# A change to a kernel

A Trainium2 kernel in raw Bass. Each change is traced through the code before it is run; then its result is given, and at the end why.

## The inputs

From the reference program:

~~~python
D_MODEL = 1024
BATCH = 1
SEQ = 1024
DEPTH = 2
GRID_W = 64
CTX_LEN = 256
EPS = 1e-6
Q_BLOCK = 128
ROPE_THETA = 10000.0
F32 = jnp.float32
POOL_WINDOWS = (2, 4, 8, 16)
POOL_GROUP = D_MODEL // 8
POOL_WIDTH = POOL_GROUP * len(POOL_WINDOWS)
DIFF_HEADS = 4
DIFF_HEAD_DIM = 64
DIFF_V_DIM = 2 * DIFF_HEAD_DIM
DIFF_QK_WIDTH = DIFF_HEADS * 2 * DIFF_HEAD_DIM
DIFF_WIDTH = DIFF_HEADS * DIFF_V_DIM
AB_IN_WIDTH = POOL_WIDTH + 2 * DIFF_QK_WIDTH + DIFF_WIDTH
AB_OUT_WIDTH = POOL_WIDTH + DIFF_WIDTH
MLA_HEADS = 16
MLA_NOPE = 64
MLA_ROPE = 32
MLA_QK = MLA_NOPE + MLA_ROPE
MLA_V = 64
MLA_Q_RANK = 384
MLA_KV_RANK = 256
FFN_HIDDEN = -(-(8 * D_MODEL) // (3 * 256)) * 256
N_AB = (DEPTH + 1) // 2
N_MLA = DEPTH // 2
kernel_name = "hybrid_pool_diffattn_mla_prefix_dit"
~~~

The reference program's inputs, by name, type and shape:

~~~text
x: float32 [1, 1024, 1024]
c: float32 [1, 1024]
ctx: float32 [1, 256, 1024]
c_ctx: float32 [1024]
mod_w: float32 [2, 1024, 6144]
mod_b: float32 [2, 6144]
norm_mix_g: float32 [2, 1024]
norm_ffn_g: float32 [2, 1024]
ffn_w_gate: float32 [2, 1024, 2816]
ffn_w_up: float32 [2, 1024, 2816]
ffn_w_down: float32 [2, 2816, 1024]
ab_w_in: float32 [1, 1024, 2048]
ab_w_out: float32 [1, 1024, 1024]
pool_w: float32 [1, 4, 128, 128]
pool_scale: float32 [1, 512]
diff_q_norm_g: float32 [1, 64]
diff_k_norm_g: float32 [1, 64]
diff_lam_q1: float32 [1, 64]
diff_lam_k1: float32 [1, 64]
diff_lam_q2: float32 [1, 64]
diff_lam_k2: float32 [1, 64]
diff_subln_g: float32 [1, 128]
mla_w_dq: float32 [1, 1024, 384]
mla_q_lat_g: float32 [1, 384]
mla_w_uq: float32 [1, 384, 1536]
mla_w_dkv: float32 [1, 1024, 288]
mla_kv_lat_g: float32 [1, 256]
mla_w_ukv: float32 [1, 256, 2048]
mla_q_norm_g: float32 [1, 96]
mla_k_norm_g: float32 [1, 96]
mla_w_out: float32 [1, 1024, 1024]
~~~

## The kernel

This version passes the check below. Parts that the changes do not touch are left out, as marked.

~~~python
from contextlib import ExitStack
import numpy as np
import concourse.bass as bass
from concourse import mybir
F32 = mybir.dt.float32
F32R = mybir.dt.float32r
ALU = mybir.AluOpType
ACT = mybir.ActivationFunctionType
AX = mybir.AxisListType
D = 1024
KT = D // 128
LAT, CTX = 1024, 256
T = LAT + CTX
DEPTH = 2
# ... lines 15 to 18 left out
HEADS1, NOPE, ROPE, VD1 = 16, 64, 32, 64
QK1 = NOPE + ROPE
Q_RANK, KV_RANK = 384, 256
# ... lines 22 to 26 left out
BANK = 512
CHUNKS = ((0, 512), (512, 512), (1024, 256))
RANGES = ((0, LAT, 0), (LAT, T, 1))
TT = T // 128
QT = LAT // 128
# ... lines 32 to 41 left out
class Piece:
    def __init__(self, stream, slots, iters):
        self.slots, self.iters, self.n0, self.uses0 = slots, iters, stream.n, list(stream.uses)
        stream.n += len(slots) * iters
        for s in slots:
            stream.uses[s] += iters
    def number(self, i, j):
        return i * len(self.slots) + (self.n0 + j)
    def filled(self, i, j):
        s = self.slots[j]
        return i * (16 * self.slots.count(s)) + 16 * (self.uses0[s] + self.slots[:j].count(s) + 1)
# ... lines 53 to 55 left out
RING = 3
class Env:
    def __init__(self, nc, dram):
        self.nc, self.dram = nc, dram
        self.live, self.clearing = [], []
    def sbuf(self, ctx):
        return lambda name, shape, dt: ctx.enter_context(self.nc.sbuf_tensor(name, shape, dt))
# ... lines 63 to 66 left out
        def sem(name):
            self.live.append(self.nc.alloc_semaphore(name=name))
            return self.live[-1]
# ... lines 70 to 73 left out
def each(eng, n):
    return eng.Fori(0, n)
def load_block(e, sp, p, i, j, src):
    sp.wait_ge(e.split_done, p.number(i, j) + 1)
    s = p.slots[j]
    sp.dma_start(e.raw[:, s, 0:src.shape[1]], src).then_inc(e.raw_full[s], 16)
def settle_pool(e):
    e.nc.gpsimd.tensor_tensor(e.spare[:, 0:1], e.ident[:, 0:1], e.ident[:, 0:1], ALU.mult)
def settle_pe(e, col):
    e.nc.tensor.matmul(e.ps[:, col:col + 1], e.ident[:], e.ident[:, 0:1], start=True, stop=True)
def split_block(e, pool, p, i, j, n):
    nc, s, num = e.nc, p.slots[j], p.number(i, j)
    pool.wait_ge(e.raw_full[s], p.filled(i, j))
    pool.wait_ge(e.w_used, num + 1)
    settle_pool(e)
    nc.gpsimd.tensor_scalar(e.whi[:, s, 0:n], e.raw[:, s, 0:n], 1.0, None, ALU.mult).then_inc(e.split_hi, 1)
    pool.wait_ge(e.split_hi, num + 1)
    nc.gpsimd.tensor_tensor(e.wlo[:, s, 0:n], e.raw[:, s, 0:n], e.whi[:, s, 0:n].bitcast(F32),
                            ALU.subtract).then_inc(e.split_done, 1)
def block_ready(e, pe, p, i, j):
    pe.wait_ge(e.split_done, p.number(i, j) + 1 + RING)
def block_used(e, eng, p, i, j):
    eng.wait_ge(e.w_used, p.number(i, j) + 1 + RING)
def free_at_start(eng, counts):
    for s, n in counts:
        eng.sem_inc(s, n)
# ... lines 100 to 107 left out
def weight_pairs(e, s, m, acts, kt=KT):
    w = lambda buf, k: buf[:, s, k * m:(k + 1) * m]
    return [(w(e.whi, k), w(e.wlo, k), *acts(k)) for k in range(kt)]
def modulation(e, mod_w):
    nc = e.nc
    with ExitStack() as ctx:
        sb, sem = e.phase(ctx)
# ... lines 115 to 123 left out
        iters = DEPTH * 12 // 3
# ... lines 125 to 218 left out
def norm(e, name, src, groups, width, gain, shift, hi, lo, ranges, load=None):
    nc = e.nc
    n_tok = ranges[-1][1]
    tt = n_tok // 128
    G = len(groups)
    order = [(g, k) for g, ks in enumerate(groups) for k in ks]
    nt = len(order)
    with ExitStack() as ctx:
        sb, sem = e.phase(ctx)
        sq = sb(f"{name}_sq", [128, 2, n_tok], F32)
        acc = sb(f"{name}_acc", [128, 2, n_tok], F32)
        rms = sb(f"{name}_rms", [128, G * tt], F32)
        rstd = sb(f"{name}_rstd", [128, G * tt], F32)
        tmp = sb(f"{name}_tmp", [128, 2, n_tok], F32)
        s = {x: sem(f"{name}_{x}") for x in ("in", "sq", "acc", "sum", "rms", "rstd", "bc", "tmp", "hi", "lo")}
        with nc.Block() as block:
# ... lines 235 to 240 left out
            def _(act):
# ... lines 242 to 248 left out
                nc.scalar.activation(rms[:], e.ps[:, 7 * BANK:7 * BANK + G * tt], ACT.Sqrt,
                                     bias=e.eps[:, 0:1], scale=1.0 / width).then_inc(s["rms"], 1)
# ... lines 251 to 319 left out
def project0(e, stream, ahi, alo):
    nc = e.nc
    S = e.scratch
    p = Piece(stream, [0, 1, 2, 3], HEADS0)
    with ExitStack() as ctx:
        sb, sem = e.phase(ctx)
        e.rings(ctx)
        cos, sin = sb("cos0", [128, LAT], F32), sb("sin0", [128, LAT], F32)
        sq = sb("p0_sq", [128, T], F32)
        xg = sb("p0_xg", [128, 2, T], F32)
        xs = sb("p0_xs", [128, 2, LAT], F32)
        rot = sb("p0_rot", [128, 2, T], F32)
        qh = sb("p0_hi", [128, 1, T], F32R)
        ql = sb("p0_lo", [128, 1, T], F32R)
        vt = sb("p0_vt", [128, T], F32)
        vs = sb("p0_vs", [128, TT, 2, VD0], F32R)
        rms = sb("p0_rms", [128, 2 * TT], F32)
        rstd = sb("p0_rstd", [128, 2 * TT], F32)
# ... lines 338 to 341 left out
        ST, TR = 6 * BANK, 7 * BANK
        with nc.Block() as block:
# ... lines 344 to 355 left out
            def _(pool):
                def rotate(i, j):
                    pool.wait_ge(s["out"], i * 12 + 3 * j + 3 + 3)
                    pool.wait_ge(s["lo"], i * 2 + j + 1)
                    nc.gpsimd.tensor_tensor(rot[:, j, 0:LAT], xg[:, j, 0:LAT], cos[:], ALU.mult).then_inc(s["mul"], 1)
                    nc.gpsimd.tensor_scalar(rot[:, j, LAT:T], xg[:, j, LAT:T], 1.0, None, ALU.mult).then_inc(s["mul"], 1)
                    pool.wait_ge(s[f"xs{j}"], i * 64 + 64)
                    nc.gpsimd.tensor_tensor(xs[:, j, :], xs[:, j, :], sin[:], ALU.mult).then_inc(s["mul"], 1)
                    pool.wait_ge(s["mul"], i * 6 + 3 * j + 3)
                    nc.gpsimd.tensor_tensor(rot[:, j, 0:LAT], rot[:, j, 0:LAT], xs[:, j, :], ALU.add).then_inc(s["rot"], 1)
# ... lines 366 to 373 left out
            def _(act):
# ... lines 375 to 390 left out
                def root(i, j):
                    act.wait_ge(s["sum"], i * 2 + j + 2)
                    act.wait_ge(s["rstd"], i * 2 + j + 1)
                    nc.scalar.activation(rms[:], e.ps[:, ST:ST + 2 * TT], ACT.Sqrt, bias=e.eps[:, 0:1],
                                         scale=1.0 / HD0).then_inc(s["rms"], 1)
# ... lines 396 to 399 left out
                def high(i, j):
                    act.wait_ge(s["nrm"], i * 2 + j + 2)
                    act.wait_ge(s["st"], i * 128 + 64 * j + 1)
                    nc.scalar.activation(qh[:, 0, :], rot[:, j, :], ACT.Copy).then_inc(s["hi"], 1)
                def store(i, j):
                    act.wait_ge(s["lo"], i * 2 + j + 3)
                    dst = S["q0"] if j == 0 else S["k0"]
                    for m in range(2):
                        for x, buf in enumerate((qh, ql)):
                            act.dma_start(dst[bass.ds(i * 4 + (2 * m + x), 1), :, :].rearrange("o p t -> p (o t)"),
                                          buf[64 * m:64 * m + 64, 0, :].bitcast(F32)).then_inc(s["st"], 16)
# ... lines 411 to 437 left out
            def _(pe):
# ... lines 439 to 445 left out
                def sums(i, j):
                    pe.wait_ge(s["out"], i * 12 + 3 * j + 3 + 3)
                    pe.wait_ge(s["rms"], i * 2 + j + 1)
                    for t in range(TT):
                        last = nc.tensor.matmul(e.ps[:, ST + 2 * t:ST + 2 * t + 2], sq[:, t * 128:(t + 1) * 128],
                                                e.sel[:, 0:2], start=True, stop=True)
                    last.then_inc(s["sum"], 1)
                def spread(i, j):
                    pe.wait_ge(s["rstd"], i * 2 + j + 2)
                    pe.wait_ge(s["nrm"], i * 2 + j + 1)
                    for t in range(TT):
                        last = nc.tensor.transpose(
                            e.ps[:, 3 * BANK + t * 128:3 * BANK + (t + 1) * 128],
                            wide[:, t * 128:(t + 1) * 128],
                            e.ident[:])
                    last.then_inc(s["bc"], 1)
# ... lines 462 to 478 left out
            def _(dve):
                def recip(i, j):
                    dve.wait_ge(s["rms"], i * 2 + j + 2)
                    nc.vector.reciprocal(rstd[:], rms[:]).then_inc(s["rec"], 1)
                    dve.wait_ge(s["rec"], i * 2 + j + 1)
                    dve.wait_ge(s["bc"], i * 2 + j + 1)
                    nc.vector.tensor_copy(wide[:].rearrange("p (m d) -> p m d", d=HD0),
                                          rstd[:].rearrange("p (m o) -> p m o", o=1).broadcast_to([128, 2 * TT, HD0]))\
                      .then_inc(s["rstd"], 1)
                def normed(i, j):
                    dve.wait_ge(s["bc"], i * 2 + j + 2)
                    dve.wait_ge(s["rot"], i * 2 + j + 3)
                    nc.vector.tensor_tensor(rot[:, j, :], rot[:, j, :], e.ps[:, 3 * BANK:3 * BANK + T],
                                            ALU.mult).then_inc(s["nrm"], 1)
                def low(i, j):
                    dve.wait_ge(s["hi"], i * 2 + j + 1)
                    nc.vector.tensor_tensor(ql[:, 0, :], rot[:, j, :], qh[:, 0, :].bitcast(F32),
                                            ALU.subtract).then_inc(s["lo"], 1)
# ... lines 497 to 519 left out
def attention0(e, ot):
    nc, S = e.nc, e.scratch
    NQ, NK = 10, 22
    with ExitStack() as ctx:
        sb, sem = e.phase(ctx)
        qs = sb("a0_q", [128, 2, 2, T], F32R)
        ks = sb("a0_k", [128, 2, 2, 2, T], F32R)
        vs = sb("a0_v", [128, 2, TT, 2, VD0], F32R)
# ... lines 528 to 542 left out
        def unit(k):
            u, kk = KEYS0[k % NK]
            first = {0: 0, 1: 4, 2: 8}[u]
            return u, kk, list(range(first, first + (4 if u < 2 else 2)))
        with nc.Block() as block:
# ... lines 548 to 566 left out
            def walk(step):
                for h in range(HEADS0):
                    for n, (q, keys) in enumerate(SLOTS0):
                        step(h, q, [NK * h + k for k in keys if NK * h + k >= 0])
                for q, keys in TAIL0:
                    step(HEADS0 - 1, None, [NK * (HEADS0 - 1) + k for k in keys])
            @block.tensor
            def _(pe):
# ... lines 575 to 588 left out
                def turn(k):
# ... lines 590 to 618 left out
                def step(h, q, keys):
                    first = [] if q is None else [score(h, q, m, c) for m in range(2) for c in range(3) if q < 8 or c == 2]
# ... lines 621 to 653 left out
            def _(act):
                def step(h, q, keys):
# ... lines 656 to 669 left out
                    for m in range(2):
# ... lines 671 to 673 left out
                        dst = probs(q, a, b) if m == 0 else p1[:, at % 2, a:b]
                        x = (2 * at + m) % 4
                        nc.scalar.activation(dst, e.ps[:, m * 3 * BANK + a:m * 3 * BANK + b], ACT.Exp,
                                             bias=nb[:, x:x + 1], accum_out=rs[:, x:x + 1]).then_inc(s["exp"], 1)
# ... lines 678 to 703 left out
def pool_mixer(e, ahi, alo):
    nc, S = e.nc, e.scratch
    segs = ((PAD, 0, LAT), (3 * PAD + LAT, LAT, CTX))
    W = LAT + CTX + 4 * PAD
    G = len(WINDOWS)
    with ExitStack() as ctx:
        sb, sem = e.phase(ctx)
# ... lines 711 to 716 left out
        with nc.Block() as block:
# ... lines 718 to 729 left out
            def low(dve, g):
                for c, (a, w) in enumerate(CHUNKS):
                    dve.wait_ge(s["hi"], 3 * g + c + 1)
                    x = VEC["pool_scale"][0] + g
                    nc.vector.scalar_tensor_tensor(alo[:, g, a:a + w], e.ps[:, (g % 2) * 3 * BANK + a:(g % 2) * 3 * BANK + a + w],
                                                   e.vec[:, x:x + 1], ahi[:, g, a:a + w].bitcast(F32),
                                                   ALU.mult, ALU.subtract).then_inc(s["lo"], 1)
            @block.vector
            def _(dve):
                dve.wait_ge(s["in"], 16 * (2 + 2 * G))
                sums = 0
                for g, w in enumerate(WINDOWS):
                    src, m = u[:, g, :], 1
# ... lines 743 to 745 left out
                    while m < w:
                        dst = (wa, wb)[m.bit_length() % 2]
# ... lines 748 to 753 left out
                        src, m = dst, 2 * m
# ... lines 755 to 761 left out
                    dve.wait_ge(s["sum"], sums)
# ... lines 763 to 779 left out
            def _(act):
                for g in range(G):
                    x = VEC["pool_scale"][0] + g
                    for c, (a, w) in enumerate(CHUNKS):
                        act.wait_ge(s["y"], 3 * g + c + 1)
                        nc.scalar.activation(ahi[:, g, a:a + w], e.ps[:, (g % 2) * 3 * BANK + a:(g % 2) * 3 * BANK + a + w],
                                             ACT.Copy, scale=e.vec[:, x:x + 1]).then_inc(s["hi"], 1)
def mix_out(e, name, stream, h, acts, n_tok, w_dram, layer, load_h=None):
# ... lines 788 to 791 left out
    with ExitStack() as ctx:
        sb, sem = e.phase(ctx)
        e.rings(ctx)
        s = {x: sem(f"{name}_{x}") for x in ("h", "chunk", "out")}
        with nc.Block() as block:
# ... lines 797 to 811 left out
            def _(pe):
                with each(pe, p.iters) as i:
                    for j in range(4):
                        block_ready(e, pe, p, i, j)
                        for c, (a, w) in enumerate(chunks):
                            pe.wait_ge(s["out"], i * 4 * n + j * n + c + 1)
                            last = products(nc, e.ps[:, a:a + w], weight_pairs(e, j, 128, lambda k: acts(k, a, w)))
                            last.then_inc(s["chunk"] if c < n - 1 else e.w_used, 1)
            @block.vector
            def _(dve):
                if load_h:
                    dve.wait_ge(s["h"], 16 * KT)
                with each(dve, p.iters) as i:
                    for j in range(4):
                        for c, (a, w) in enumerate(chunks):
                            if c < n - 1:
                                dve.wait_ge(s["chunk"], i * 4 * (n - 1) + j * (n - 1) + c + 1)
# ... lines 829 to 837 left out
def ffn(e, name, stream, h, ahi, alo, n_tok, w_dram, layer):
# ... lines 839 to 842 left out
    first = Piece(stream, [0, 1, 2, 0], 1)
    mid = Piece(stream, [1, 2, 0, 1, 2, 0], pairs - 1)
    end = Piece(stream, [1, 2], 1)
    with ExitStack() as ctx:
        sb, sem = e.phase(ctx)
# ... lines 848 to 852 left out
        s = {x: sem(f"{name}_{x}") for x in ("gate", "silu", "up", "prod", "hi", "lo", "down", "out")}
        NB = KT * n
        with nc.Block() as block:
            @block.sync
            def _(sp):
                e.clear_old(sp)
                free_at_start(sp, [(s["silu"], n), (s["prod"], n), (s["out"], 2), (s["down"], 1)])
                def load(p, i, j, at):
                    load_block(e, sp, p, i, j, w_dram[bass.ds(at, 1), :, :].rearrange("o p f -> p (o f)"))
# ... lines 862 to 911 left out
            def done(eng, p, i, j, at, c, which):
                if c < n - 1:
                    eng.wait_ge(s[which], at * (n - 1) + c + 1)
# ... lines 915 to 917 left out
            def _(act):
                def tile(p, i, jg, at, t):
# ... lines 920 to 923 left out
                    for c, (a, w) in enumerate(chunks):
# ... lines 925 to 927 left out
                        nc.scalar.activation(hh[:, t, a:a + w], hm[:, a:a + w], ACT.Copy).then_inc(s["hi"], 1)
# ... lines 929 to 965 left out
def latents1(e, stream, ahi, alo, cq, ck, kx, ksq, cos, sin):
    nc = e.nc
    p = Piece(stream, [0, 1, 2, 0, 1, 2], 1)
    R = slice(NOPE, QK1)
    with ExitStack() as ctx:
        sb, sem = e.phase(ctx)
        e.rings(ctx, 3)
        xs = sb("l1_swapped", [128, LAT], F32)
        s = {x: sem("l1_" + x) for x in ("tab", "chunk", "out", "xs", "mul")}
        jobs = [(j, c) for j in range(6) for c in range(2 if j < 3 else 3)]
        with nc.Block() as block:
            @block.sync
            def _(sp):
                e.clear_old(sp)
                sp.dma_start(cos[R, :], e.dram["cos1"]).then_inc(s["tab"], 16)
                sp.dma_start(sin[R, :], e.dram["sin1"]).then_inc(s["tab"], 16)
                for j in range(6):
                    load_block(e, sp, p, 0, j, e.dram["w_down1"][j, :, :])
                sp.wait_ge(s["out"], len(jobs))
                for a, b in ((64, 80), (80, 64)):
                    sp.dma_start(xs[a:a + 16, :], kx[b:b + 16, 0:LAT]).then_inc(s["xs"], 16)
            @block.gpsimd
            def _(pool):
                for j in range(6):
                    split_block(e, pool, p, 0, j, 1024)
                pool.wait_ge(s["tab"], 32)
                pool.wait_ge(s["xs"], 32)
                nc.gpsimd.tensor_tensor(kx[R, 0:LAT], kx[R, 0:LAT], cos[R, :], ALU.mult).then_inc(s["mul"], 1)
                nc.gpsimd.tensor_tensor(xs[R, :], xs[R, :], sin[R, :], ALU.mult).then_inc(s["mul"], 1)
                pool.wait_ge(s["mul"], 2)
                nc.gpsimd.tensor_tensor(kx[R, 0:LAT], kx[R, 0:LAT], xs[R, :], ALU.add).then_inc(s["mul"], 1)
                pool.wait_ge(s["mul"], 3)
            @block.tensor
            def _(pe):
                for n, (j, c) in enumerate(jobs):
                    a, w = CHUNKS[c]
                    if c == 0:
                        block_ready(e, pe, p, 0, j)
                    if n >= 6:
                        pe.wait_ge(s["out"], n - 5)
                    last = products(nc, e.ps[:, (n % 6) * BANK:(n % 6) * BANK + w],
                                    weight_pairs(e, p.slots[j], 128, lambda k: (ahi[:, k, a:a + w], alo[:, k, a:a + w])))
                    last.then_inc(s["chunk"] if c < (1 if j < 3 else 2) else e.w_used, 1)
            @block.scalar
            def _(act):
                chunks = 0
                a0, _b0 = VEC["k_g1"]
                for n, (j, c) in enumerate(jobs):
                    a, w = CHUNKS[c]
                    if c < (1 if j < 3 else 2):
                        chunks += 1
                        act.wait_ge(s["chunk"], chunks)
                    else:
                        block_used(e, act, p, 0, j)
                    o = e.ps[:, (n % 6) * BANK:(n % 6) * BANK + w]
                    if j < 3:
                        ins = nc.scalar.activation(cq[:, j, a:a + w], o, ACT.Copy)
                    elif j < 5:
                        ins = nc.scalar.activation(ck[:, j - 3, a:a + w], o, ACT.Copy)
                    else:
                        nc.scalar.activation(ksq[R, a:a + w], o[R, :], ACT.Square)
# ... lines 1027 to 1051 stand in the diff
        with nc.Block() as block:
# ... lines 1053 to 1185 stand in the diff
                    act.wait_ge(s["turn"], h * 2 + c + 3)
                    nc.scalar.activation(vs[:, t0:t0 + n, 0, :], e.ps[:, TR:TR + n * 64].rearrange("p (t v) -> p t v", v=64),
                                         ACT.Copy).then_inc(s["vhi"], 1)
                def store(h, j):
                    act.wait_ge(s["lo"], h * 2 + j + 3)
                    st, dst, bufs = ((s["stq"], S["q1"], (qh, ql)), (s["stk"], S["k1"], (kh, kl)))[j]
# ... lines 1192 to 1201 stand in the diff
            @block.vector
# ... lines 1203 to 1221 stand in the diff
                    t0, n = VCH[c]
# ... lines 1223 to 1241 stand in the diff
        sb, sem = e.phase(ctx)
        qs = sb("a1_q", [128, 2, 2, LAT], F32R)
        ks = sb("a1_k", [128, 2, 2, T], F32R)
        vs = sb("a1_v", [128, 2, TT, 3 * VD1], F32R)
        p = sb("a1_p", [128, 2, LAT], F32)
        ph, pl = sb("a1_ph", [128, 2, LAT], F32R), sb("a1_pl", [128, 2, LAT], F32R)
        raw, rec, whole = sb("a1_raw", [128, LAT], F32), sb("a1_recip", [64, LAT], F32), sb("a1_whole", [128, LAT], F32)
        top, neg = sb("a1_top", [128, QT, 3], F32), sb("a1_negmax", [128, QT], F32R)
        ident = sb("a1_ident", [128, 128], F32R)
        s = {x: sem("a1_" + x) for x in ("qk0", "qk1", "v0", "v1", "rows", "aux", "auxr", "neg", "st", "exp", "pl",
                                         "pv", "raw", "rec", "whole", "ohi", "out")}
        OB, XB = 4 * BANK, 6 * BANK
        KS, MAXES = TT, 20
        AUX = MAXES + 2
        UNITS = {1: range(0, 3), 2: range(3, 6), 3: range(6, 9), 4: range(9, 12), 5: range(12, 15), 6: range(15, 18),
                 7: range(18, 20), 8: range(20, 22)}
        def unit(u):
            return (u // 2, u % 2) if u < 16 else (2 * (u - 16), 2)
        def walk(eng, step):
            def head(h, par, tiles, more=True):
                for kk in range(KS):
                    step(h, par, tiles, kk, more)
            head(0, 0, (0, None))
            with each(eng, HEADS1 // 2 - 1) as i:
                head(i * 2 + 1, 1, (i, i))
                head(i * 2 + 2, 0, (i + 1, i))
            head(HEADS1 - 1, 1, (HEADS1 // 2 - 1,) * 2, False)
        with nc.Block() as block:
            @block.sync
            def _(sp):
                e.clear_old(sp)
                free_at_start(sp, [(s["auxr"], 2), (s["exp"], 8), (s["pv"], 2), (s["raw"], 1),
                                   (s["whole"], 1), (s["ohi"], 1), (s["out"], 1), (s["neg"], 1)])
                def load(h, par, first):
                    if not first:
                        sp.wait_ge(s["st"], h * 2 * KS - 2 * KS)
                    for x in range(2):
                        sp.dma_start(qs[0:QK1, par, x, :].bitcast(F32), S["q1"][bass.ds(h * 2 + x, 1), :, :]
                                     .rearrange("o p t -> p (o t)")).then_inc(s[f"qk{par}"], 16)
                        sp.dma_start(ks[0:QK1, par, x, :].bitcast(F32), S["k1"][bass.ds(h * 2 + x, 1), :, :]
                                     .rearrange("o p t -> p (o t)")).then_inc(s[f"qk{par}"], 16)
                    if not first:
                        sp.wait_ge(s["pv"], h * KS - KS + 2)
                    sp.dma_start(vs[:, par, :, :].rearrange("p t v -> p (t v)").bitcast(F32),
                                 S["v1"][bass.ds(h, 1), :, :].rearrange("o p f -> p (o f)")).then_inc(s[f"v{par}"], 16)
                load(0, 0, True)
# ... lines 1288 to 1357 left out
            def _(dve):
                def read_aux(g, par, u):
                    bank = XB + (u % 2) * BANK
                    dve.wait_ge(s["aux"], g * AUX + u + 1)
                    if u >= MAXES:
                        x = u - MAXES
                        nc.vector.tensor_copy(qs[QK1:QK1 + 1, par, 0, x * BANK:(x + 1) * BANK],
                                              e.ps[QK1:QK1 + 1, bank:bank + BANK]).then_inc(s["auxr"], 1)
# ... lines 1366 to 1387 left out
                def recip(g, x):
                    if x == 0:
                        dve.wait_ge(s["raw"], g + 2)
                        dve.wait_ge(s["whole"], g + 1)
                    nc.vector.reciprocal(rec[:, x * 128:(x + 1) * 128], raw[64:128, x * 128:(x + 1) * 128]).then_inc(s["rec"], 1)
                def divide(g, par):
                    dve.wait_ge(s["rec"], g * QT + QT)
# ... lines 1395 to 1397 left out
                def low(g, par, tile):
                    dve.wait_ge(s["ohi"], g + 2)
                    nc.vector.tensor_tensor(place(ol, par, tile), whole[64 * par:64 * par + 64, :],
                                            place(oh, par, tile).bitcast(F32), ALU.subtract).then_inc(s["out"], 1)
                zeros = p[:].rearrange("p x t -> p (x t)")[QK1:QK1 + 1, :]
                nc.vector.memset(zeros, 0.0).then_inc(s["rows"], 1)
                nc.vector.tensor_copy(ident[:], e.ident[:]).then_inc(s["rows"], 1)
                dve.wait_ge(s["rows"], 2)
                for par in range(2):
                    nc.vector.tensor_scalar(ks[QK1:QK1 + 1, par, 0, :], zeros[:, 0:T], 1.0, None, ALU.add).then_inc(s["rows"], 1)
                    nc.vector.tensor_copy(ks[QK1:QK1 + 1, par, 1, :], zeros[:, 0:T]).then_inc(s["rows"], 1)
                    nc.vector.tensor_copy(qs[QK1:QK1 + 1, par, 1, :], zeros[:, 0:LAT]).then_inc(s["rows"], 1)
# ... lines 1410 to 1416 left out
                dve.wait_ge(s["out"], HEADS1 + 1)
            @block.scalar
            def _(act):
# ... lines 1420 to 1433 left out
                def copy_out(g):
                    act.wait_ge(s["pv"], g * KS + KS + 2)
                    act.wait_ge(s["whole"], g + 1)
                    nc.scalar.activation(raw[:, :], e.ps[:, OB:OB + LAT], ACT.Copy).then_inc(s["raw"], 1)
                def high(g, par, tile):
                    act.wait_ge(s["whole"], g + 2)
                    nc.scalar.activation(place(oh, par, tile), whole[64 * par:64 * par + 64, :], ACT.Copy).then_inc(s["ohi"], 1)
# ... lines 1441 to 1453 left out
def program(nc, dram, out):
    e = Env(nc, dram)
    stream = Stream()
    top = ExitStack()
    with top:
        sb = e.sbuf(top)
        def sem(name):
            return top.enter_context(nc.semaphore(name))
        e.scratch = {n: nc.dram_tensor("scratch_" + n, shape, dt, kind="Internal").ap() for n, shape, dt in (
# ... lines 1463 to 1466 left out
        e.ps = top.enter_context(nc.psum_tensor("ps", [128, 8 * BANK], F32))
        e.vec, e.ident, e.sel = sb("vec", [128, NVEC], F32), sb("ident", [128, 128], F32), sb("sel", [128, 130], F32)
        e.eps, e.neg_lam, e.subln = sb("eps", [128, 1], F32), sb("neg_lam", [128, 1], F32), sb("subln", [128, 1], F32)
# ... lines 1470 to 1473 left out
        e.consts, stored = sem("consts"), sem("stored")
        e.raw_full = [sem(f"raw_full{i}") for i in range(4)]
        e.split_hi, e.split_done, e.w_used = sem("split_hi"), sem("split_done"), sem("w_used")
        def rings(ctx, slots=4, width=1024, split=True):
# ... lines 1478 to 1486 left out
        with nc.Block() as block:
            @block.gpsimd
            def _(pool):
                pool.sem_inc(e.split_done, RING)
            @block.tensor
            def _(pe):
                pe.sem_inc(e.w_used, RING)
        def acts(c, name, n_tok=T, tiles=KT):
            return (e.sbuf(c)(name + "_hi", [128, tiles, n_tok], F32R), e.sbuf(c)(name + "_lo", [128, tiles, n_tok], F32R))
        def adaln(name, h, hi, lo, which, layer, part, n_tok=T, load=None):
            ranges = RANGES if n_tok == T else RANGES[:1]
            norm(e, name, lambda k: h[:, k, 0:n_tok], [list(range(KT))], D,
                 lambda k, c: e.gain[:, which, k, c:c + 1],
                 lambda k, c: e.mod[:, layer * 48 + part * 8 + k, c:c + 1],
                 lambda k: hi[:, k, :], lambda k: lo[:, k, :], ranges, load)
        with ExitStack() as c:
            hi, lo = acts(c, "mix0")
            with ExitStack() as c2:
                x = e.sbuf(c2)("x0", [128, KT, T], F32)
                adaln("norm_mix0", x, hi, lo, 0, 0, 0, load=lambda k: dram["x"][k, :, :])
            project0(e, stream, hi, lo)
        h = sb("residual", [128, KT, T], F32)
        with ExitStack() as c:
# ... lines 1510 to 1515 left out
            def load_x(sp, loaded):
                for k in range(KT):
                    sp.dma_start(h[:, k, :], dram["x"][k, :, :]).then_inc(loaded, 16)
            mix_out(e, "out0", stream, h, lambda k, a, w: (hi[:, k, a:a + w], lo[:, k, a:a + w]), T, dram["w_out0"], 0,
                    load_x)
        with ExitStack() as c:
            hi, lo = acts(c, "ffn0_in")
            adaln("norm_ffn0", h, hi, lo, 1, 0, 3)
            ffn(e, "ffn0", stream, h, hi, lo, T, dram["w_ffn"][0], 0)
        with ExitStack() as c:
            new = e.sbuf(c)
            kx, ksq = new("kx", [128, T], F32), new("ksq", [128, T], F32)
            cos, sin = new("cos1", [128, LAT], F32), new("sin1", [128, LAT], F32)
            cq, ck = new("cq", [128, Q_RANK // 128, LAT], F32), new("ck", [128, KV_RANK // 128, T], F32)
            with ExitStack() as c2:
                hi, lo = acts(c2, "mix1")
                adaln("norm_mix1", h, hi, lo, 2, 1, 0)
                latents1(e, stream, hi, lo, cq, ck, kx, ksq, cos, sin)
            cqh, cql = acts(c, "cq", LAT, Q_RANK // 128)
            ckh, ckl = acts(c, "ck", T, KV_RANK // 128)
            qg, kg = VEC["qlat_g"][0], VEC["kvlat_g"][0]
            norm(e, "norm_q", lambda k: cq[:, k, :], [[0, 1, 2]], Q_RANK, lambda k, c_: e.vec[:, qg + k:qg + k + 1], None,
# ... lines 1538 to 1544 stand in the diff
            mix_out(e, "out1", stream, h, lambda k, a, w: (oh[:, k, a:a + w], ol[:, k, a:a + w]), LAT, dram["w_out1"], 1)
        with ExitStack() as c:
            hi, lo = acts(c, "ffn1_in", LAT)
            adaln("norm_ffn1", h, hi, lo, 3, 1, 3, LAT)
            ffn(e, "ffn1", stream, h, hi, lo, LAT, dram["w_ffn"][1], 1)
        with nc.Block() as block:
            @block.sync
            def _(sp):
                for k in range(KT):
                    sp.dma_start(out[k, :, :], h[:, k, 0:LAT]).then_inc(stored, 16)
                sp.wait_ge(stored, 16 * KT)
def _rope(rot_dim):
    n = rot_dim // 4
    freqs = (10000.0 ** (-np.arange(n, dtype=np.float32) / n)).astype(np.float32)
    t = np.arange(LAT)
    row, col = (t // GRID_W).astype(np.float32), (t % GRID_W).astype(np.float32)
    ang = np.concatenate([freqs[:, None] * row, freqs[:, None] * col], axis=0)
    cos, sin = np.cos(ang), np.sin(ang)
    return np.concatenate([cos, cos]).astype(np.float32), np.concatenate([-sin, sin]).astype(np.float32)
def _edges():
    out = np.ones((len(WINDOWS), 2 * PAD), np.float32)
# ... lines 1566 to 1627 left out
def kernel(**inputs):
# ... lines 1629 to 1632 left out
    dram = {k: nc.dram_tensor("in_" + k, v.shape, mybir.dt.from_np(v.dtype), kind="ExternalInput").ap()
# ... lines 1634 to 1638 left out
~~~

## The check

Each version is built for the chip and then run in the instruction-level simulator with its race detector on. The run must end, and the outputs must be finite and agree with the reference within bounds. A version can fail by a data race, a semaphore race, a deadlock, NaN or inf, wrong values, a read of memory that it has not written, or a refusal by the build. The simulator fills memory that was never written with NaN and refuses most reads of bytes that still belong to an earlier tile.

## Change 1, to the kernel above

~~~diff
--- before.py
+++ after.py
@@ -1027,25 +1027,28 @@
                         ins = nc.scalar.activation(kx[R, a:a + w], o[R, :], ACT.Copy, scale=e.vec[R, a0:a0 + 1])
                     ins.then_inc(s["out"], 1)
                 act.wait_ge(s["out"], len(jobs))
-def heads1(e, stream, cqh, cql, ckh, ckl, kx, ksq, cos, sin):
+def heads1(e, stream, cqh, cql, ckh, ckl, kx, ksq, cos, sin, cq, ck):
     nc, S = e.nc, e.scratch
-    p = Piece(stream, [0, 1, 2, 3], HEADS1 // 2)
+    first = Piece(stream, [0, 1], 1)
+    mid = Piece(stream, [2, 3, 0, 1], HEADS1 // 2 - 1)
+    end = Piece(stream, [2, 3], 1)
     KQ, KK = Q_RANK // 128, KV_RANK // 128
     R = slice(NOPE, QK1)
     QT = LAT // 128
     with ExitStack() as ctx:
         sb, sem = e.phase(ctx)
         e.rings(ctx, 4, KQ * 128)
-        qsq = sb("h1_qsq", [128, LAT], F32)
-        xg = sb("h1_xg", [128, LAT], F32)
-        xs = sb("h1_xs", [128, LAT], F32)
+        qsqs = sb("h1_qsq", [128, LAT], F32), cq[:, 0, :]
+        xgs = sb("h1_xg", [128, LAT], F32), cq[:, 1, :]
+        xss = sb("h1_xs", [128, LAT], F32), cq[:, 2, :]
+        vts = sb("h1_vt0", [64, T], F32), sb("h1_vt1", [64, T], F32)
+        kxs, ksqs = (kx, ck[:, 0, :]), (ksq, ck[:, 1, :])
         kn = sb("h1_kn", [128, T], F32)
-        vt = sb("h1_vt", [64, T], F32)
         vs = sb("h1_vs", [128, TT, 3, VD1], F32R)
         qh, ql = sb("h1_qh", [128, LAT], F32R), sb("h1_ql", [128, LAT], F32R)
         kh, kl = sb("h1_kh", [128, T], F32R), sb("h1_kl", [128, T], F32R)
-        rms, rstd = sb("h1_rms", [128, TT], F32), sb("h1_rstd", [128, TT], F32)
-        s = {x: sem("h1_" + x) for x in ("chunk", "out", "sum", "xs", "mul", "rot", "rms", "rstd", "bc", "nrm", "hi", "lo",
+        rms, rstd = sb("h1_rms", [128, 2, 16], F32), sb("h1_rstd", [128, 2, 16], F32)
+        s = {x: sem("h1_" + x) for x in ("chunk", "out", "sum", "xs0", "xs1", "mul", "rot", "rms", "rstd", "bc", "nrm", "hi", "lo",
                                          "turn", "vhi", "vlo", "stq", "stk", "stv", "ones")}
         ST, TR, RB = 6 * BANK, 7 * BANK, 3 * BANK
         VCH = ((0, 8), (8, 2))
@@ -1053,133 +1056,151 @@
             @block.sync
             def _(sp):
                 e.clear_old(sp)
-                free_at_start(sp, [(s["out"], 3), (s["sum"], 2), (s["rot"], 1), (s["rms"], 1), (s["rstd"], 1), (s["bc"], 1),
+                free_at_start(sp, [(s["out"], 3), (s["sum"], 2), (s["rot"], 1), (s["rms"], 2), (s["rstd"], 2), (s["bc"], 2),
                                    (s["nrm"], 1), (s["lo"], 2), (s["turn"], 2), (s["vlo"], 1), (s["stq"], 1), (s["stk"], 1),
                                    (s["stv"], 1)])
-                with each(sp, p.iters) as i:
-                    for j in range(4):
-                        src = (e.dram["w_uq"], e.dram["w_ukv"])[j % 2]
-                        load_block(e, sp, p, i, j, src[bass.ds(i * 2 + j // 2, 1), :, :].rearrange("o p f -> p (o f)"))
+                def load(p, i, j, h):
+                    for x in range(2):
+                        src = (e.dram["w_uq"], e.dram["w_ukv"])[x]
+                        load_block(e, sp, p, i, j + x, src[bass.ds(h, 1), :, :].rearrange("o p f -> p (o f)"))
+                load(first, 0, 0, 0)
+                with each(sp, mid.iters) as i:
+                    load(mid, i, 0, i * 2 + 1)
+                    load(mid, i, 2, i * 2 + 2)
+                load(end, 0, 0, HEADS1 - 1)
+            def parity(p, j):
+                return 0 if p is end or j == 0 else 1
+            def walk(eng, head):
+                head(first, 0, 0, 0, None)
+                with each(eng, mid.iters) as i:
+                    head(mid, i, 0, i * 2 + 1, i * 2)
+                    head(mid, i, 2, i * 2 + 2, i * 2 + 1)
+                head(end, 0, 0, HEADS1 - 1, HEADS1 - 2)
             @block.gpsimd
             def _(pool):
-                def rotate(i, x):
-                    h = i * 2 + x
-                    pool.wait_ge(e.split_done, p.number(i, 2 * x + 1) + 1 + RING)
-                    pool.wait_ge(s["xs"], h * 32 + 32)
+                def rotate(h, x, p, i, j):
+                    xg, xs = xgs[x], xss[x]
+                    pool.wait_ge(e.split_done, p.number(i, j + 1) + 1 + RING)
+                    pool.wait_ge(s[f"xs{x}"], (h - x) * 16 + 32)
                     nc.gpsimd.tensor_tensor(xg[R, :], xg[R, :], cos[R, :], ALU.mult).then_inc(s["mul"], 1)
                     pool.wait_ge(s["mul"], h * 2 + 1)
                     nc.gpsimd.tensor_tensor(xs[R, :], xs[R, :], sin[R, :], ALU.mult).then_inc(s["mul"], 1)
                     pool.wait_ge(s["mul"], h * 2 + 2)
                     nc.gpsimd.tensor_tensor(xg[R, :], xg[R, :], xs[R, :], ALU.add).then_inc(s["rot"], 1)
                     pool.wait_ge(s["rot"], h + 2)
-                with each(pool, p.iters) as i:
-                    split_block(e, pool, p, i, 0, KQ * 128)
-                    split_block(e, pool, p, i, 1, KK * 128)
-                    rotate(i, 0)
-                    split_block(e, pool, p, i, 2, KQ * 128)
-                    split_block(e, pool, p, i, 3, KK * 128)
-                    rotate(i, 1)
+                def head(p, i, j, m, h):
+                    split_block(e, pool, p, i, j, KQ * 128)
+                    split_block(e, pool, p, i, j + 1, KK * 128)
+                    if h is not None:
+                        rotate(h, parity(p, j), p, i, j)
+                walk(pool, head)
+                rotate(HEADS1 - 1, 1, end, 0, 0)
             @block.tensor
             def _(pe):
-                def head(i, x):
-                    h = i * 2 + x
-                    block_ready(e, pe, p, i, 2 * x)
+                def project_q(p, i, j, m):
+                    block_ready(e, pe, p, i, j)
                     for c in range(2):
                         a, w = CHUNKS[c]
-                        pe.wait_ge(s["out"], h * 5 + c + 1)
+                        pe.wait_ge(s["out"], m * 5 + c + 1)
                         last = products(nc, e.ps[:, a:a + w],
-                                        weight_pairs(e, 2 * x, 128, lambda k: (cqh[:, k, a:a + w], cql[:, k, a:a + w]), KQ))
+                                        weight_pairs(e, p.slots[j], 128, lambda k: (cqh[:, k, a:a + w], cql[:, k, a:a + w]), KQ))
                         last.then_inc(s["chunk"] if c < 1 else e.w_used, 1)
-                    block_ready(e, pe, p, i, 2 * x + 1)
+                def project_kv(p, i, j, m):
+                    block_ready(e, pe, p, i, j)
                     for c, (a, w) in enumerate(CHUNKS):
-                        pe.wait_ge(s["out"], h * 5 + 3 + (c + 1 if c < 2 else 0))
+                        pe.wait_ge(s["out"], m * 5 + 3 + (c + 1 if c < 2 else 0))
                         last = products(nc, e.ps[:, a:a + w],
-                                        weight_pairs(e, 2 * x + 1, 128, lambda k: (ckh[:, k, a:a + w], ckl[:, k, a:a + w]), KK))
+                                        weight_pairs(e, p.slots[j], 128, lambda k: (ckh[:, k, a:a + w], ckl[:, k, a:a + w]), KK))
                         last.then_inc(s["chunk"] if c < 2 else e.w_used, 1)
-                    sums(h, 0)
-                    for c, (t0, n) in enumerate(VCH):
-                        pe.wait_ge(s["out"], h * 5 + 5 + 3)
-                        pe.wait_ge(s["vlo"], h * 2 + c + 1)
-                        settle_pe(e, TR)
-                        for t in range(n):
-                            last = nc.tensor.transpose(e.ps[:, TR + t * 64:TR + (t + 1) * 64],
-                                                       vt[:, (t0 + t) * 128:(t0 + t + 1) * 128], e.ident[0:64, 0:64])
-                        last.then_inc(s["turn"], 1)
-                        if c == 0:
-                            spread(h, 0)
-                            sums(h, 1)
-                    spread(h, 1)
-                def sums(h, j):
-                    src, tt = ((qsq, QT), (ksq, TT))[j]
+                def sums(h, x, j):
+                    src, tt = ((qsqs[x], QT), (ksqs[x], TT))[j]
                     pe.wait_ge(s["out"], h * 5 + (2, 5)[j] + 3)
-                    pe.wait_ge(s["rms"], h * 2 + j + 1)
+                    if j == 0:
+                        pe.wait_ge(s["rms"], h * 2 + 2)
                     for t in range(tt):
-                        last = nc.tensor.matmul(e.ps[:, ST + t:ST + t + 1], src[0:QK1, t * 128:(t + 1) * 128],
+                        last = nc.tensor.matmul(e.ps[:, ST + j * 16 + t:ST + j * 16 + t + 1], src[0:QK1, t * 128:(t + 1) * 128],
                                                 e.sel[0:QK1, 2:3], start=True, stop=True)
                     last.then_inc(s["sum"], 1)
+                def turn(h, x, c):
+                    t0, n = VCH[c]
+                    pe.wait_ge(s["out"], h * 5 + 5 + 3)
+                    pe.wait_ge(s["vlo"], h * 2 + c + 1)
+                    settle_pe(e, TR)
+                    for t in range(n):
+                        last = nc.tensor.transpose(e.ps[:, TR + t * 64:TR + (t + 1) * 64],
+                                                   vts[x][:, (t0 + t) * 128:(t0 + t + 1) * 128], e.ident[0:64, 0:64])
+                    last.then_inc(s["turn"], 1)
                 def spread(h, j):
-                    pe.wait_ge(s["rstd"], h * 2 + j + 2)
+                    pe.wait_ge(s["rstd"], h * 2 + j + 3)
                     pe.wait_ge(s["nrm"], h * 2 + j + 1)
                     for t in range((QT, TT)[j]):
                         last = nc.tensor.transpose(e.ps[:, RB + t * 128:RB + (t + 1) * 128],
-                                                   rstd[:, t:t + 1].broadcast_to([128, 128]), e.ident[:])
+                                                   rstd[:, j, t:t + 1].broadcast_to([128, 128]), e.ident[:])
                     last.then_inc(s["bc"], 1)
-                with each(pe, p.iters) as i:
-                    head(i, 0)
-                    head(i, 1)
+                def start(h, x):
+                    sums(h, x, 0)
+                    sums(h, x, 1)
+                    turn(h, x, 0)
+                def finish(h, x):
+                    spread(h, 0)
+                    turn(h, x, 1)
+                    spread(h, 1)
+                def head(p, i, j, m, h):
+                    x = parity(p, j)
+                    project_q(p, i, j, m)
+                    if h is not None:
+                        start(h, x)
+                    project_kv(p, i, j + 1, m)
+                    if h is not None:
+                        finish(h, x)
+                walk(pe, head)
+                start(HEADS1 - 1, 1)
+                finish(HEADS1 - 1, 1)
             @block.scalar
             def _(act):
                 kg = VEC["k_g1"][0]
-                def head(i, x):
-                    h = i * 2 + x
-                    act.wait_ge(s["sum"], h * 2 + 1)
-                    act.wait_ge(s["lo"], h * 2 + 1)
+                def copy_q(p, i, j, m, x):
+                    if m is not None:
+                        act.wait_ge(s["sum"], m * 2 - 1)
+                        act.wait_ge(s["lo"], m * 2 - 1)
                     for c in range(2):
                         a, w = CHUNKS[c]
                         if c < 1:
-                            act.wait_ge(s["chunk"], h * 3 + 1)
+                            act.wait_ge(s["chunk"], (0 if m is None else m) * 3 + 1)
                         else:
-                            block_used(e, act, p, i, 2 * x)
-                        nc.scalar.activation(qsq[0:QK1, a:a + w], e.ps[0:QK1, a:a + w], ACT.Square)
-                        nc.scalar.activation(xg[0:QK1, a:a + w], e.ps[0:QK1, a:a + w], ACT.Copy,
+                            block_used(e, act, p, i, j)
+                        nc.scalar.activation(qsqs[x][0:QK1, a:a + w], e.ps[0:QK1, a:a + w], ACT.Square)
+                        nc.scalar.activation(xgs[x][0:QK1, a:a + w], e.ps[0:QK1, a:a + w], ACT.Copy,
                                              scale=e.qg1[0:QK1, :]).then_inc(s["out"], 1)
-                    act.wait_ge(s["out"], h * 5 + 2 + 3)
+                    act.wait_ge(s["out"], (0 if m is None else m) * 5 + 2 + 3)
+                    if m is not None:
+                        act.wait_ge(s["rot"], m)
                     for a, b in ((64, 80), (80, 64)):
-                        act.dma_start(xs[a:a + 16, :], xg[b:b + 16, :]).then_inc(s["xs"], 16)
-                    act.wait_ge(s["sum"], h * 2 + 2)
-                    act.wait_ge(s["nrm"], h * 2 + 1)
-                    act.wait_ge(s["turn"], h * 2 + 2)
+                        act.dma_start(xss[x][a:a + 16, :], xgs[x][b:b + 16, :]).then_inc(s[f"xs{x}"], 16)
+                def copy_kv(p, i, j, m, x):
+                    if m is not None:
+                        act.wait_ge(s["sum"], m * 2)
+                        act.wait_ge(s["nrm"], m * 2 - 1)
+                        act.wait_ge(s["turn"], m * 2)
                     for c, (a, w) in enumerate(CHUNKS):
                         if c < 2:
-                            act.wait_ge(s["chunk"], h * 3 + 2 + c)
+                            act.wait_ge(s["chunk"], (0 if m is None else m) * 3 + 2 + c)
                         else:
-                            block_used(e, act, p, i, 2 * x + 1)
-                        nc.scalar.activation(ksq[0:NOPE, a:a + w], e.ps[0:NOPE, a:a + w], ACT.Square)
-                        nc.scalar.activation(kx[0:NOPE, a:a + w], e.ps[0:NOPE, a:a + w], ACT.Copy,
+                            block_used(e, act, p, i, j)
+                        nc.scalar.activation(ksqs[x][0:NOPE, a:a + w], e.ps[0:NOPE, a:a + w], ACT.Square)
+                        nc.scalar.activation(kxs[x][0:NOPE, a:a + w], e.ps[0:NOPE, a:a + w], ACT.Copy,
                                              scale=e.vec[0:NOPE, kg:kg + 1])
-                        nc.scalar.activation(vt[:, a:a + w], e.ps[64:128, a:a + w], ACT.Copy).then_inc(s["out"], 1)
-                    root(h, 0)
-                    act.wait_ge(s["stv"], h * 16 + 1)
-                    vhigh(h, 0)
-                    root(h, 1)
-                    high(h, 0)
-                    vhigh(h, 1)
-                    store(h, 0)
-                    high(h, 1)
-                    act.wait_ge(s["vlo"], h * 2 + 2 + 1)
-                    act.dma_start(S["v1"][bass.ds(h, 1), :, :].rearrange("o p f -> p (o f)"),
-                                  vs[:].rearrange("p t x v -> p (t x v)").bitcast(F32)).then_inc(s["stv"], 16)
-                    store(h, 1)
+                        nc.scalar.activation(vts[x][:, a:a + w], e.ps[64:128, a:a + w], ACT.Copy).then_inc(s["out"], 1)
                 def root(h, j):
                     tt = (QT, TT)[j]
-                    act.wait_ge(s["sum"], h * 2 + j + 3)
+                    act.wait_ge(s["sum"], h * 2 + 4)
                     act.wait_ge(s["rstd"], h * 2 + j + 1)
-                    nc.scalar.activation(rms[:, 0:tt], e.ps[:, ST:ST + tt], ACT.Sqrt, bias=e.eps[:, 0:1],
+                    nc.scalar.activation(rms[:, j, 0:tt], e.ps[:, ST + j * 16:ST + j * 16 + tt], ACT.Sqrt, bias=e.eps[:, 0:1],
                                          scale=1.0 / QK1).then_inc(s["rms"], 1)
-                def high(h, j):
+                def high(h, x, j):
                     act.wait_ge(s["nrm"], h * 2 + j + 2)
                     act.wait_ge(s["stq" if j == 0 else "stk"], h * 32 + 1)
-                    dst, src = ((qh, xg), (kh, kn))[j]
+                    dst, src = ((qh, xgs[x]), (kh, kn))[j]
                     nc.scalar.activation(dst[0:QK1, :], src[0:QK1, :], ACT.Copy).then_inc(s["hi"], 1)
                 def vhigh(h, c):
                     t0, n = VCH[c]
@@ -1192,10 +1213,32 @@
                     for x, buf in enumerate(bufs):
                         act.dma_start(dst[bass.ds(h * 2 + x, 1), :, :].rearrange("o p t -> p (o t)"),
                                       buf[0:QK1, :].bitcast(F32)).then_inc(st, 16)
-                act.wait_ge(s["ones"], TT)
-                with each(act, p.iters) as i:
-                    head(i, 0)
-                    head(i, 1)
+                def start(h, x):
+                    root(h, 0)
+                    root(h, 1)
+                    act.wait_ge(s["stv"], h * 16 + 1)
+                    vhigh(h, 0)
+                def finish(h, x):
+                    high(h, x, 0)
+                    vhigh(h, 1)
+                    high(h, x, 1)
+                    store(h, 0)
+                    act.wait_ge(s["vlo"], h * 2 + 2 + 1)
+                    act.dma_start(S["v1"][bass.ds(h, 1), :, :].rearrange("o p f -> p (o f)"),
+                                  vs[:].rearrange("p t x v -> p (t x v)").bitcast(F32)).then_inc(s["stv"], 16)
+                    store(h, 1)
+                def head(p, i, j, m, h):
+                    x = parity(p, j) if h is not None else 1
+                    copy_q(p, i, j, None if h is None else m, 1 - x)
+                    if h is not None:
+                        start(h, x)
+                    copy_kv(p, i, j + 1, None if h is None else m, 1 - x)
+                    if h is not None:
+                        finish(h, x)
+                act.wait_ge(s["ones"], TT + 2)
+                walk(act, head)
+                start(HEADS1 - 1, 1)
+                finish(HEADS1 - 1, 1)
                 act.wait_ge(s["stq"], HEADS1 * 32 + 1)
                 act.wait_ge(s["stk"], HEADS1 * 32 + 1)
                 act.wait_ge(s["stv"], HEADS1 * 16 + 1)
@@ -1203,19 +1246,21 @@
             def _(dve):
                 def recip(h, j):
                     tt = (QT, TT)[j]
-                    dve.wait_ge(s["rms"], h * 2 + j + 2)
+                    dve.wait_ge(s["rms"], h * 2 + j + 3)
                     dve.wait_ge(s["bc"], h * 2 + j + 1)
-                    nc.vector.reciprocal(rstd[:, 0:tt], rms[:, 0:tt]).then_inc(s["rstd"], 1)
-                def normed(h, j):
-                    dve.wait_ge(s["bc"], h * 2 + j + 2)
+                    nc.vector.reciprocal(rstd[:, j, 0:tt], rms[:, j, 0:tt]).then_inc(s["rstd"], 1)
+                def normed(h, x, j):
+                    dve.wait_ge(s["bc"], h * 2 + j + 3)
                     if j == 0:
                         dve.wait_ge(s["rot"], h + 2)
-                    dst, src, n = ((xg, xg, LAT), (kn, kx, T))[j]
+                    else:
+                        dve.wait_ge(s["lo"], h * 2 + 2)
+                    dst, src, n = ((xgs[x], xgs[x], LAT), (kn, kxs[x], T))[j]
                     nc.vector.tensor_tensor(dst[0:QK1, :], src[0:QK1, :], e.ps[0:QK1, RB:RB + n],
                                             ALU.mult).then_inc(s["nrm"], 1)
-                def low(h, j):
+                def low(h, x, j):
                     dve.wait_ge(s["hi"], h * 2 + j + 1)
-                    dst, src, hi = ((ql, xg, qh), (kl, kn, kh))[j]
+                    dst, src, hi = ((ql, xgs[x], qh), (kl, kn, kh))[j]
                     nc.vector.tensor_tensor(dst[0:QK1, :], src[0:QK1, :], hi[0:QK1, :].bitcast(F32),
                                             ALU.subtract).then_inc(s["lo"], 1)
                 def vlow(h, c):
@@ -1223,19 +1268,22 @@
                     dve.wait_ge(s["vhi"], h * 2 + c + 1)
                     nc.vector.tensor_tensor(vs[:, t0:t0 + n, 2, :], e.ps[:, TR:TR + n * 64].rearrange("p (t v) -> p t v", v=64),
                                             vs[:, t0:t0 + n, 0, :].bitcast(F32), ALU.subtract).then_inc(s["vlo"], 1)
+                def finish(h, x):
+                    recip(h, 0)
+                    recip(h, 1)
+                    vlow(h, 0)
+                    normed(h, x, 0)
+                    normed(h, x, 1)
+                    low(h, x, 0)
+                    vlow(h, 1)
+                    low(h, x, 1)
                 for t in range(TT):
                     nc.vector.tensor_copy(vs[:, t, 1, :], e.sel[:, 2:2 + VD1]).then_inc(s["ones"], 1)
-                with each(dve, p.iters) as i:
-                    for x in range(2):
-                        h = i * 2 + x
-                        recip(h, 0)
-                        vlow(h, 0)
-                        normed(h, 0)
-                        recip(h, 1)
-                        low(h, 0)
-                        vlow(h, 1)
-                        normed(h, 1)
-                        low(h, 1)
+                nc.vector.tensor_copy(kxs[1][R, :], kx[R, :]).then_inc(s["ones"], 1)
+                nc.vector.tensor_copy(ksqs[1][R, :], ksq[R, :]).then_inc(s["ones"], 1)
+                with each(dve, HEADS1 // 2) as i:
+                    finish(i * 2, 0)
+                    finish(i * 2 + 1, 1)
 def attention1(e, oh, ol):
     nc, S = e.nc, e.scratch
     with ExitStack() as ctx:
@@ -1538,7 +1586,7 @@
                  lambda k: cqh[:, k, :], lambda k: cql[:, k, :], ((0, LAT, 0),))
             norm(e, "norm_kv", lambda k: ck[:, k, :], [[0, 1]], KV_RANK, lambda k, c_: e.vec[:, kg + k:kg + k + 1], None,
                  lambda k: ckh[:, k, :], lambda k: ckl[:, k, :], ((0, T, 0),))
-            heads1(e, stream, cqh, cql, ckh, ckl, kx, ksq, cos, sin)
+            heads1(e, stream, cqh, cql, ckh, ckl, kx, ksq, cos, sin, cq, ck)
         with ExitStack() as c:
             oh, ol = acts(c, "o1", LAT)
             attention1(e, oh, ol)
~~~

### Trace

1. Hunks in order.
- `heads1` head: three Pieces `first`, `mid`, `end`; second copies of qsq, xg, xs in `cq[:, 0..2]`, of kx, ksq in `ck[:, 0..1]`; `vt` doubled; `rms`, `rstd` become [128, 2, 16]; `xs` splits into `xs0`, `xs1`.
- Sync: `rms`, `rstd`, `bc` start at 2; loads follow the new Pieces.
- Pool: `rotate(h)` moves behind the splits of head h+1.
- PE: order per step m (h = m-1) is project_q(m), sums(h,0), sums(h,1), turn(h,0), project_kv(m), spread(h,0), turn(h,1), spread(h,1); sums go to `ST + j*16`.
- ACT: copy_q(m), root, root, vhigh0, copy_kv(m), high0, vhigh1, high1, stores.
- DVE: new order recip0, recip1, vlow0, normed0, normed1, low0, vlow1, low1; a new `lo` wait; two copies of rows R.
- `program` passes `cq`, `ck`.

2. Ring and parity. Slots run 0,1 | 2,3,0,1 ×7 | 2,3, the same sequence as before, with consecutive block numbers; `filled` counts per slot from `uses0`. `parity` gives 0 for `mid` j=0 (h = 2i) and `end` (h = 14), 1 for j=2 (h = 2i+1). ACT's m = 0 gets x = 1, so buffer 0. Buffer index equals head mod 2 throughout.

3. Reuse of `cq`, `ck`. Their last readers are `norm_q` and `norm_kv`, earlier blocks; the kernel relies on block boundaries between phases, and `e.phase` is left out. Rows 0:96 of `cq[:, 0]`, `cq[:, 1]` are written by copy_q(1) before use; `xss[1]` rows 64:96 by the two DMAs. Rows R of `ck` come from the new copies; ACT's `wait_ge(s["ones"], TT + 2)` covers all 12 increments, and PE's sums(1,1) follows ACT's `out`. Both copy operands start at partition 64.

4. `xs0`, `xs1`. rotate(h) waits `(h - x)*16 + 32`: h=0: 32, h=1: 32 on `xs1`, h=2: 64, h=15: 256 after 8 heads × 32. The next DMA on that semaphore, for head h+2, waits `rot >= m` = h+2, which is rotate(h) complete (start 1, +h+1). That wait also guards the overwrite of `xss`.

5. Counts after an event of head h: sum(h,j) = 2h+j+3, rms, rstd, bc likewise 2h+j+3, nrm = 2h+j+2, lo = 2h+j+3, turn = 2h+c+3.
copy_q(m): `sum >= 2m-1` is sums(m-2,0), last reader of `qsqs[x]`; `lo >= 2m-1` is low(m-2,0), last reader of `xgs[x]`. copy_kv(m): `sum >= 2m` is sums(m-2,1); `nrm >= 2m-1` is normed(m-2,1); `turn >= 2m` is turn(m-2,1). For m=1 the values 1, 1, 2, 1, 2 are met by the starting counts. Each write has its guard.

6. Bank 6. Do PE writes meet ACT reads? root(h,j) waits `sum >= 2h+4`, both sums done. sums(h,0) waits `rms >= 2h+2`, root(h-1,1) done; sums(h,1) follows in PE order, and the Trainium skill, "PSUM — Partial Sum Buffer", states that matmuls start and complete in program order. Each matmul has `start=True, stop=True`, so cleared bits leave data intact. root's write of `rms[:, j]` waits `rstd >= 2h+j+1`, recip(h-1,j). recip waits `rms >= 2h+j+3` and `bc >= 2h+j+1`, spread(h-1,j), the last reader of `rstd[:, j]`. The bank is kept apart.

7. Banks 3 to 5. spread(h,j) waits `rstd >= 2h+j+3` and `nrm >= 2h+j+1`, the previous normed; normed waits `bc >= 2h+j+3`. Sound. Banks 0 to 2 keep the old `out` waits with m for h, and ACT still counts 2 then 3 per head.

8. `kn`. normed(h,1) waits `lo >= 2h+2`, low(h-1,1), which waited on high(h-1,1). `qh`, `ql`: high(h,0) waits `stq >= 32h+1`, and low(h,0) waits on that high. `vs`: vhigh0 waits `stv`; the store waits `vlo >= 2h+3`, vlow(h,1).

9. Deadlock, DVE's new order? normed1 needs spread(h,1), which on PE stands behind turn(h,1), needing `vlo >= 2h+2` = vlow(h,0), issued earlier on DVE. high1 needs normed1; vhigh1 needs turn1; low0 needs high0; vlow1 needs vhigh1; low1 needs high1; store0 needs low0. No cycle there.

10. Deadlock through the Pool? normed(h,0) needs rotate(h), which follows the splits of head h+1's blocks 2m and 2m+1. Split of block num waits `w_used >= num+1` with start 3: block num-3 used. Block 2m+1 needs block 2m-2, project_q(m-1), done earlier. rotate(h) needs the xs DMAs of copy_q(h), which wait `rot >= h`, rotate(h-2). Loads wait on split num-3. project_q(m+1) needs block 2m+2, split after rotate(h) and after block 2m-1 is used. At the end rotate(15) waits `end.number(0,1)+4`, met. No cycle.

11. rotate(h) writes `xg` rows R while the xs DMAs read them? It waits for both of those DMAs first, and they follow `out >= 5m+5`. Reads of rows 0:64 written by ACT are ordered through the chain out, DMA, xs, rot. normed(h,1) reads `kxs[x]`: sums(h,1) waited `out >= 5h+8`, then root, recip, spread; the increment sits on the last activation of a FIFO queue, as a completion signal.

12. Bank 7. turn(h,0) waits `vlo >= 2h+1`, vlow(h-1,1); turn(h,1) waits vlow(h,0); vlow follows vhigh, so ACT and DVE do not overlap. `settle_pe` writes after these waits.

13. Skippable wait values. `lo >= 2m-1`: can `lo` run past before ACT waits? Past the starting counts these are `wait_ge` on single-engine counters incrementing by 1 in order, so each value names one instruction. `rot >= m` on ACT names rotate(m-2), from the Pool alone. `mul` waits are unchanged. `split_done` in rotate names the split just issued.

14. Space. Growth is `h1_vt1`, 5120 bytes, plus 176 bytes for `rms`, `rstd`. Live: h 40960, kx/ksq 10240, cos/sin 8192, cq 12288, ck 10240, cqh/cql 24576, ckh/ckl 20480, rings 18432, qsq/xg/xs 12288, vt 10240, kn 5120, vs 7680, qh/ql 8192, kh/kl 10240, rms/rstd 256: 199424 bytes. The Trainium skill, "SBUF — State Buffer", gives about 208 KiB usable, leaving about 13,400 for constants whose sizes are partly left out.

15. Loop expressions. `(h - x)*16 + 32` and `m*2 - 1` are formed on the loop register; `h is not None` works on an expression object. Subtraction on a register expression stands in `attention1` as `h * 2 * KS - 2 * KS`, and values stay non-negative: i=0 gives 1.

16. Weighing. No cycle, wrong index or unguarded write was found. The riskiest new access is ACT's overwrite of `xgs[x]` and the DMA into `xss[x]` two heads later, closed by `lo >= m*2 - 1` and `rot >= m`. Remaining doubt lies in space and in the left-out lines. The forecast is a pass.

Verdict before the run: it passes the check (chance of passing: 77 in 100).

### Result

The version passed the check.

## Why change 1 passed

A near version failed with a data race:

~~~text
PsumBankConflict: PSUM bank conflict (core 0): Activation READ(ps) and the earlier PE WRITE(ps) both use PSUM bank 6, partitions 0-31, and nothing orders them: the earlier instruction is PE instruction #8613 and engine Activation is only synchronized with PE instructions through #8603.
Prior Instruction I-8291 :  PE Matmult out=[dt.float32@ps_set+3097:[[4096, 128], [1, 1]]] in=[dt.float32@sel_set+2:[[130, 96], [1, 1]], dt.float32@ksq_set+1152:[[1280, 96], [1, 128]]] start_tensor_calc=True stop_tensor_calc=True tile_size=(128, 128) tile_position=(0, 0)  update:S[h1_sum]++1
[cut]
~~~

From that version to this one:

~~~diff
--- before.py
+++ after.py
@@ -1116,5 +1116,6 @@
                     src, tt = ((qsqs[x], QT), (ksqs[x], TT))[j]
                     pe.wait_ge(s["out"], h * 5 + (2, 5)[j] + 3)
-                    pe.wait_ge(s["rms"], h * 2 + j + 1)
+                    if j == 0:
+                        pe.wait_ge(s["rms"], h * 2 + 2)
                     for t in range(tt):
                         last = nc.tensor.matmul(e.ps[:, ST + j * 16 + t:ST + j * 16 + t + 1], src[0:QK1, t * 128:(t + 1) * 128],
@@ -1193,5 +1194,5 @@
                 def root(h, j):
                     tt = (QT, TT)[j]
-                    act.wait_ge(s["sum"], h * 2 + j + 3)
+                    act.wait_ge(s["sum"], h * 2 + 4)
                     act.wait_ge(s["rstd"], h * 2 + j + 1)
                     nc.scalar.activation(rms[:, j, 0:tt], e.ps[:, ST + j * 16:ST + j * 16 + tt], ACT.Sqrt, bias=e.eps[:, 0:1],
~~~

The weakest place is PSUM bank 6. The change puts both sums of a head in it, at `ST + j * 16`, and PE now issues `sums(h, x, 0)` and `sums(h, x, 1)` back to back. The deciding rule comes from the Trainium skill, "PSUM — Partial Sum Buffer": two engines on one bank and quadrant collide even on disjoint columns. The message reports the conflict in the same terms, by bank 6 and partitions 0-31.

In the near version root(0,0) waited `sum >= h * 2 + j + 3` = 3, which sums(0,0) meets (start 2, plus 1). sums(0,1) waited `rms >= h * 2 + j + 1` = 2, the starting count, so it ran freely. The prior instruction I-8291 reads `ksq_set+1152` = 9 × 128 and writes column 3097 = 3072 + 16 + 9: the last matmul of sums(·,1), which updates `h1_sum`. The reader is root(h,0) of the same head: `root` is the only ACT read of bank 6 in `heads1`, and root(h,1) already waited for this matmul. The gap of 10 from #8603 to #8613 matches the ten matmuls of sums(h,1).

`act.wait_ge(s["sum"], h * 2 + 4)` holds both roots until that matmul completes. `pe.wait_ge(s["rms"], h * 2 + 2)` holds the next head's first write until root(h-1,1) is done, and sums(h,1) follows it in PE order. The near wait, 2h+1, named only root(h-1,0). In the old kernel the sums and roots alternated through `rms`. On a chip the skill page gives a collision error and wrong reads; not run.

The trace in hindsight. Step 6 decided it: it named both waits that separate this version from the failing one, with the right counts, sum 2h+4 and rms 2h+2. Step 10 is loose at the first two heads: the xs DMAs of copy_q(h) "wait `rot >= h`, rotate(h-2)" names a rotate only from h = 2, since copy_q(0) gets `m` None and has no `rot` wait, and at h = 1 the starting count of 1 meets it; the absence of a cycle stands. The sum of 199424 bytes in step 14 recounts correctly. Step 3 rested on the left-out `e.phase` and block boundaries, step 14 on unseen constants and ring sizes, step 15 on an analogy with `attention1`. The pass settles space, the loop expressions and the reuse of `cq` and `ck` for the build and simulator.

To carry over. When a change packs two results into different columns of one PSUM bank and issues their matmuls back to back, check that the reader of the first waits for the last matmul into that bank, and that the next round's first write waits for the last read.
